# A change to a kernel

A Trainium2 kernel in raw Bass. Each change is traced through the code before it is run; then its result is given, and at the end why.

## The inputs

From the reference program:

~~~python
D_MODEL = 2048
BATCH = 1
SEQ = 256
DEPTH = 1
D_CONV = D_MODEL // 2
CONV_WIDTH = 3
N_HEADS = 16
N_KV_HEADS = 4
HEAD_DIM = 64
D_ATTN = N_HEADS * HEAD_DIM
D_KV = N_KV_HEADS * HEAD_DIM
WINDOW = 128
BLOCK = 128
ROPE_THETA = 10000.0
N_BRANCH = 2
D_FF = 5632
EPS = 1e-6
SPLIT_SIZES = (D_CONV, D_CONV, D_CONV, D_ATTN, D_KV, D_KV, D_MODEL, D_MODEL)
SPLIT_POINTS = tuple(int(p) for p in np.cumsum(SPLIT_SIZES)[:-1])
D_IN_PROJ = int(sum(SPLIT_SIZES))
D_MIX = D_MODEL
CONV_CH = D_MIX // 2
N_Q_HEADS = (D_MIX - CONV_CH) // HEAD_DIM
N_KV_HEADS_2 = 2
GQA_GROUP = N_Q_HEADS // N_KV_HEADS_2
ATTN_CH = N_Q_HEADS * HEAD_DIM
KV_CH = N_KV_HEADS_2 * HEAD_DIM
IN_COLS = 2 * CONV_CH + ATTN_CH + 2 * KV_CH
CONV_K = 31
ROT_DIM = HEAD_DIM // 4
ROPE_THETA_2 = 500000.0
N_KEYS = 128
N_EXPERTS = N_KEYS * N_KEYS
PEER_HEADS = 8
PEER_KEY_DIM = 256
PEER_HALF = PEER_KEY_DIM // 2
PEER_TOPK = 16
PEER_CHUNK = 128
_drawn_inputs = setup_inputs
def setup_inputs(seed=0):
    out = dict(first_inputs(seed))
    for name, value in second_inputs(seed + 1).items():
        if name != "x":
            out[name + "_2"] = value
    return out
def setup_inputs(seed=0):
    import zlib
    import numpy as np
    out = dict(_drawn_inputs(seed))
    spreads = {}
    factors = {'b_gate': 4.656,
     'sink_logits': 8.0,
     'norm1_g_2': 2.89,
     'conv_ln_g_2': 13.504,
     'conv_ln_b_2': 13.058,
     'q_norm_g_2': 7.602,
     'k_norm_g_2': 8.0,
     'attn_sinks_2': 164.902,
     'conv_dw_b_2': 6.001,
     'norm2_g_2': 5.788}
    for name, (base, spread) in spreads.items():
        noise = np.random.default_rng([zlib.crc32(name.encode()), seed]).standard_normal(out[name].shape)
        drawn = base * np.exp(spread * noise) if base else spread * noise
        out[name] = __import__('jax').numpy.asarray(drawn.astype(out[name].dtype))
    for name, factor in factors.items():
        out[name] = (out[name] * factor).astype(out[name].dtype)
    return out
~~~

## The kernel

This version passes the check below. Parts that the changes do not touch are left out, as marked.

~~~python
from contextlib import ExitStack
import numpy as np
import concourse.bass as bass
from concourse import mybir
F32 = mybir.dt.float32
F32R = mybir.dt.float32r
I32 = mybir.dt.int32
U32 = mybir.dt.uint32
ALU = mybir.AluOpType
ACT = mybir.ActivationFunctionType
AX = mybir.AxisListType
D = 2048
S = 256
EPS = 1e-6
NRAW = 5
NHI = 4
LOOK = 3
CONSTS = {}
PARAMS = {}
def _columns(table, sizes):
    at = 0
    for name, n in sizes:
        table[name] = (at, n)
# ... lines 24 to 30 stand in the diff
    c = np.zeros((128, N_CONST), np.float32)
    def put(name, a):
        at, n = CONSTS[name]
        c[:, at:at + n] = np.asarray(a, np.float32).reshape(128, n)
    put("ident", np.eye(128))
    put("mean", np.full((128, 128), 1.0 / 1024))
    q = np.arange(256).reshape(2, 128).T[:, :, None]
    k = np.arange(256)[None, None, :]
    put("mask1", np.where(np.abs(k - q) <= 128, 0.0, -1e30))
    put("mask2", np.where((k <= q) & (q - k < 128), 0.0, -1e30))
    inv = np.float32(10000.0) ** (-np.arange(32, dtype=np.float32) / np.float32(32))
    ang = (q.astype(np.float32) * inv[None, None, :]).astype(np.float32)
    put("cos", np.concatenate([np.cos(ang), np.cos(ang)], -1))
# ... lines 44 to 50 stand in the diff
        self.sem, self.n, self.queue, self.passed = sem, 0, [], {}
    def wait(self, *marks):
        for m in marks:
            if m is None:
                continue
            if isinstance(m, list):
                self.wait(*m)
                continue
            sem, value = m
            if self.passed.get(id(sem), 0) < value:
                self.passed[id(sem)] = value
                self.queue.append(lambda e, sem=sem, value=value: e.wait_ge(sem, value))
    def do(self, fn, *marks):
        self.wait(*marks)
        self.n += 1
        self.queue.append(lambda e: fn(e).then_inc(self.sem, 1))
        return (self.sem, self.n)
    def dma(self, fn, landing, *marks):
        self.wait(*marks)
        landing[1] += 16
        self.queue.append(lambda e: fn(e).then_inc(landing[0], 16))
        return (landing[0], landing[1])
    def run(self, e):
        for step in self.queue:
            step(e)
# ... lines 76 to 79 left out
def _program(nc, a, out, ctx):
    def sem(name):
        return ctx.enter_context(nc.semaphore(name))
    PE, DV, AC, PO, SP = [Engine(sem("s_" + n)) for n in ("pe", "dve", "act", "pool", "sp")]
    base = [16640]
    def at(name, shape, dt=F32, offset=None):
        size = 4 * int(np.prod(shape[1:]))
        if offset is None:
            offset = base[0]
            base[0] += (size + 31) // 32 * 32
            assert base[0] <= 229344, (name, base[0])
        return nc.alloc_sbuf_tensor_at(name, shape, dt, offset=offset)
    CONST = at("CONST", [128, N_CONST])
    PAR = at("PAR", [128, N_PARAM])
    SINK = at("SINK", [128, 2, 16])
    QKG = at("QKG", [128, 2, 64])
    SM = at("SM", [128, 256])
    ROT = at("ROT", [128, 12, 16])
# ... lines 98 to 103 stand in the diff
    HI = at("HI", [128, NHI, 1024], F32R)
    LO = at("LO", [128, NHI, 1024], F32R)
    XH = at("XH", [128, 16, S], F32R)
    XL = at("XL", [128, 16, S], F32R)
    FH = at("FH", [128, 16, S], F32R)
    FL = at("FL", [128, 16, S], F32R)
    arena = base[0]
    def over(name, shape, where, dt=F32):
        return at(name, shape, dt, offset=arena + where)
    K = 1024
    QT = over("QT", [128, 8, S], 0)
    KT = over("KT", [128, 4, S], 8 * K)
    V1 = over("V1", [128, 2, 256], 12 * K)
    GA = over("GA", [128, 16, S], 14 * K)
    GT = over("GT", [128, 4, S], 30 * K)
    AV = [over(f"AV{i}", [128, 4, S], 4 * K * i) for i in range(2)]
    GV = [over(f"GV{i}", [128, 4, S], 8 * K + 4 * K * i) for i in range(2)]
    GB1 = over("GB1", [128, D], 16 * K)
    QT2 = QT
    KT2 = over("KT2", [128, 2, S], 8 * K)
    V2 = over("V2", [128, 2, 128], 10 * K)
    PT2 = over("PT2", [128, 2, 16, 128], 11 * K)
    Z2 = over("Z2", [128, 2, 1280], 11 * K)
    KD2 = over("KD2", [128, 2, 2, 128], 21 * K)
    HP = over("HP", [128, 8, 286], 27 * K)
    SG = over("SG", [128, 4, S], 36 * K)
    SUB = over("SUB", [128, 2, 16, 128], 0)
    KEYT = over("KEYT", [128, 16, 128], 16 * K)
    QH = [over(f"QH{i}", [128, 4, S], 24 * K + 4 * K * i) for i in range(2)]
# ... lines 133 to 142 stand in the diff
    def const(name):
        o, n = CONSTS[name]
        return CONST[:, o:o + n]
    def par(name, i, n=1):
        o, _ = PARAMS[name]
        return PAR[:, o + i:o + i + n]
    ident = const("ident")
    def landing(name):
        return [sem(name), 0]
    l_x = landing("l_x")
    l_xt = [landing(f"l_x{t}") for t in range(2)]
# ... lines 154 to 160 stand in the diff
    m_x = [SP.dma(lambda e, t=t: e.dma_start(RES[:, t, :], xin[:, t, :]), l_xt[t]) for t in range(2)]
    m_const = SP.dma(lambda e: e.dma_start(CONST[:], a["consts"]), l_const)
    m_gb = SP.dma(lambda e: e.dma_start(GB[:], rows(a["norms"][0])), l_gb)
    m_par = PO.dma(lambda e: e.dma_start(PAR[:], a["params"]), l_par)
    for dst, src in ((SINK[:, 0, :], rows(a["sinks"][0])), (SINK[:, 1, :], rows(a["sinks"][1])),
                     (QKG[:, 0, :], rows(a["qkg"][0])), (QKG[:, 1, :], rows(a["qkg"][1])),
                     (POSI[:], a["pos"])):
        m_small = PO.dma(lambda e, dst=dst, src=src: e.dma_start(dst, src), l_small)
    units = []
    def add_units(name, groups, width=512):
        w = a[name]
        for g in groups:
            for u in range(w.shape[1]):
                units.append((w[g, u], 2 * width))
    add_units("w_in", [6, 7, 8, 2, 4, 0, 3, 5, 1, 9, 10, 11, 12])
    add_units("w_out_a", range(4))
    for g in range(4):
        add_units("w_in", [13 + g])
        add_units("w_o_attn", [g])
    add_units("w_mix_out", range(4))
    thirds = [range(0, 4), range(4, 8), range(8, 11)]
    for th in thirds:
        for q in th:
            add_units("ffn_w_up", [q, 11 + q])
        for g in range(4):
            for u in range(2 * th[0], 2 * th[-1] + 2):
                units.append((a["ffn_w_down"][g, u], 1024))
    add_units("w_in_2q", [0, 1])
    add_units("w_in_2kv", [0], 256)
    add_units("w_in_2c", [2, 0, 3, 1])
    for u0 in (4, 0):
# ... lines 192 to 198 stand in the diff
            while len(landed) <= min(i + NRAW - 1, len(units) - 1):
                j = len(landed)
                free = [hi_done[j - NRAW], lo_done[j - NRAW]] if j >= NRAW else None
                src, w = units[j]
                landed.append(SP.dma(lambda e, j=j, src=src, w=w: e.dma_start(RAW[:, j % NRAW, 0:w], src),
                                     l_raw[j % NRAW], free))
            w = units[i][1]
# ... lines 206 to 212 stand in the diff
    rate = [1]
    def advance(gens):
        while gens:
            try:
                next(gens[0])
                return
            except StopIteration:
                gens.pop(0)
    def step():
        advance(evacuations)
        for _ in range(rate[0]):
            advance(background)
    def settle():
        while evacuations:
            advance(evacuations)
    def flush():
        settle()
        while background:
            advance(background)
    groups = [0]
    acc_free = [None, None]
    def product(by_token, nk, xh, xl, ready, k0=0, width=512):
        pair = groups[0] % 2
        groups[0] += 1
        banks = [bank(2 * pair), bank(2 * pair + 1)]
        for u in range(nk // 2):
            if u == 3:
                settle()
            i = len(mm_done)
            prepare(i + LOOK)
            hi = HI[:, i % NHI, 0:2 * width].rearrange("p (k n) -> p k n", k=2)
            lo = LO[:, i % NHI, 0:2 * width].rearrange("p (k n) -> p k n", k=2)
            first, last = u == 0, u == nk // 2 - 1
            def fn(e, u=u, hi=hi, lo=lo, first=first, last=last):
                if by_token:
                    for t in range(2):
                        o = banks[t][:, 0:width]
                        for k in range(2):
                            x, y = (z[:, k0 + 2 * u + k, 128 * t:128 * t + 128] for z in (xh, xl))
                            f, l = first and k == 0, last and k == 1
                            e.matmul(o, x, hi[:, k, :], start=f, stop=False, skip_group_check=True)
                            e.matmul(o, x, lo[:, k, :], start=False, stop=False, skip_group_check=True)
                            m = e.matmul(o, y, hi[:, k, :], start=False, stop=l, skip_group_check=True)
                    return m
                for c in range(width // 128):
                    o = banks[c // 2][:, 256 * (c % 2):256 * (c % 2) + 256]
                    for k in range(2):
                        x, y = (z[:, k0 + 2 * u + k, :] for z in (xh, xl))
                        h, w = (z[:, k, 128 * c:128 * c + 128] for z in (hi, lo))
                        f, l = first and k == 0 and c % 2 == 0, last and k == 1 and c % 2 == 1
                        e.matmul(o, h, x, start=f, stop=False, skip_group_check=True)
                        e.matmul(o, h, y, start=False, stop=False, skip_group_check=True)
                        m = e.matmul(o, w, x, start=False, stop=l, skip_group_check=True)
                return m
            mm_done.append(PE.do(fn, hi_done[i], lo_done[i], acc_free[pair] if first else None,
                                 ready(k0 + 2 * u + 1)))
            step()
        return pair, banks, mm_done[-1]
    t_next = [0]
    t_free = [None] * 4
    def spare():
        i = t_next[0] % 4
        t_next[0] += 1
        return i, bank(4 + i), t_free[i]
    def rstd(ss, inv_n, v, y, m):
        m1 = DV.do(lambda e: e.tensor_scalar(v, ss, inv_n, EPS, ALU.mult, ALU.add), m)
        m2 = DV.do(lambda e: e.reciprocal(y, v), m1)
        m3 = AC.do(lambda e: e.activation(y, y, ACT.Sqrt), m2)
        m4 = DV.do(lambda e: e.tensor_tensor(ss, y, y, ALU.mult), m3)
        m5 = DV.do(lambda e: e.tensor_tensor(ss, ss, v, ALU.mult), m4)
        m6 = DV.do(lambda e: e.tensor_scalar(ss, ss, -0.5, 1.5, ALU.mult, ALU.add), m5)
        return DV.do(lambda e: e.tensor_tensor(y, y, ss, ALU.mult), m6)
# ... lines 285 to 300 left out
    def normed(parts, gb, m_g, free):
        y, m_y = scale_of(parts, m_ssq[0])
        m_un, marks, reads = {}, [], []
# ... lines 304 to 307 left out
        for q in range(4):
# ... lines 309 to 311 left out
            for t in range(2):
                i, b, fr = spare()
                def fn(e, q=q, t=t, b=b):
                    for j in range(4):
                        c = 128 * (4 * q + j)
                        m = e.transpose(b[:, 128 * j:128 * j + 128], UN[:, t, c:c + 128], ident)
                    return m
                m = PE.do(fn, m_un[q, t], fr, m_const)
                src = b.rearrange("p (k s) -> p k s", k=4)
# ... lines 321 to 328 left out
    def split(dh, dl, src, *m):
        mh = AC.do(lambda e: e.activation(dh, src, ACT.Copy), *m)
        ml = DV.do(lambda e: e.tensor_tensor(dl, src, dh.bitcast(F32), ALU.subtract), mh, *m)
        return [mh, ml]
    def two(b):
        return b.rearrange("p (c s) -> p c s", c=2)
    def attention(nkv, q_tok, k_tok, v_tok, qt_, kt_, sc, pt, mask, sink, at0, m_in, res_box):
        per = 8 // nkv
        m_q, m_k = [], []
        for t in range(2):
            for g in range(2):
                i, b, fr = spare()
                def fn(e, t=t, g=g, b=b):
                    for j in range(4):
                        c = 128 * (4 * g + j)
                        m = e.transpose(b[:, 128 * j:128 * j + 128], q_tok[:, t, c:c + 128], ident)
                    return m
# ... lines 346 to 351 left out
            i, b, fr = spare()
            def fn(e, t=t, b=b):
                for j in range(nkv):
                    m = e.transpose(b[:, 128 * j:128 * j + 128], k_tok[:, t, j, :], ident)
                return m
# ... lines 357 to 364 left out
        for qt in range(2):
            m_s = []
            for hh in range(4):
                for r in range(2):
                    i, b, fr = spare()
                    def fn(e, hh=hh, r=r, b=b, qt=qt):
                        for j in range(2):
                            h = 2 * hh + j
                            m = e.matmul(b[:, 256 * j:256 * j + 256],
                                         qt_[64 * r:64 * r + 64, h, 128 * qt:128 * qt + 128],
                                         kt_[64 * r:64 * r + 64, h // per, :], start=True, stop=True,
                                         skip_group_check=True)
                        return m
# ... lines 378 to 407 left out
            for g in range(4):
                for kb in range(2):
                    i, b, fr = spare()
                    def fn(e, g=g, kb=kb, b=b):
                        for j in range(4):
                            m = e.transpose(b[:, 128 * j:128 * j + 128], sc[:, 4 * g + j, 128 * kb:128 * kb + 128],
                                            ident)
                        return m
                    m = PE.do(fn, fr, m_n[g])
                    d = pt[:, kb, 4 * g:4 * g + 4, :]
                    src = b.rearrange("p (k s) -> p k s", k=4)
# ... lines 419 to 426 left out
            for half in range(2):
                i, b, fr = spare()
                def fn(e, half=half, b=b):
                    for h0 in range(4 * half, 4 * half + 4, per):
                        kv = h0 // per
                        c = 128 * (h0 - 4 * half)
                        for r in range(2):
                            for kb in range(2):
                                rhs = pt[:, kb, 2 * h0:2 * h0 + 2 * per, :].rearrange(
                                    "p (h r) s -> p r h s", r=2)[:, r]
                                m = e.matmul(b[64 * r:64 * r + 64, c:c + 128 * per],
                                             v_tok[:, kb, 64 * kv:64 * kv + 64], rhs,
                                             start=kb == 0, stop=kb == 1, skip_group_check=True)
                    return m
# ... lines 441 to 451 left out
    x_ready, m_un, m_un_read = normed(1, GB, m_gb, None)
# ... lines 453 to 459 left out
    def rope(dst, src, t, nh, m):
# ... lines 461 to 463 left out
        before = m_rope[-1] if m_rope else None
        m1 = DV.do(lambda e: e.tensor_tensor(dst, src, c, ALU.mult), m, m_un_read)
        m2 = DV.do(lambda e: e.tensor_tensor(w[:, :, 0:32], src[:, :, 32:64],
                                             s[:, :, 0:32].to_broadcast([128, nh, 32]), ALU.mult), before)
        m3 = DV.do(lambda e: e.tensor_tensor(w[:, :, 32:64], src[:, :, 0:32],
# ... lines 469 to 471 left out
    for g in range(2):
        pair, banks, m = product(True, 16, XH, XL, x_ready)
        free = []
        for t in range(2):
            r, _ = rope(q_tok[:, t, 512 * g:512 * g + 512].rearrange("p (h d) -> p h d", d=64),
                        banks[t].rearrange("p (h d) -> p h d", d=64), t, 8, m)
            free.append(r)
        acc_free[pair] = free
    pair, banks, m = product(True, 16, XH, XL, x_ready)
    free = []
    for t in range(2):
        r, w = rope(k_tok[:, t, :, 0:64], banks[t][:, 0:256].rearrange("p (h d) -> p h d", d=64), t, 4, m)
        m_rope.append(DV.do(lambda e, t=t: e.tensor_copy(k_tok[:, t, :, 64:128], k_tok[:, t, :, 0:64]), w))
        free += [r, AC.do(lambda e, t=t, b=banks[t]: e.activation(V1[:, t, :], b[:, 256:512], ACT.Copy), m, r)]
    acc_free[pair] = free
# ... lines 487 to 491 left out
    CT = GB[:, 0:1024].rearrange("p (c s) -> p c s", c=4)
    PR = GB[:, 1024:2048].rearrange("p (c s) -> p c s", c=4)
# ... lines 494 to 500 left out
    for half in range(2):
        pair, banks, m = product(False, 16, XH, XL, x_ready)
        acc_free[pair] = m_ct = [AC.do(lambda e, i=i, b=banks[i]: e.activation(CT[:, 2 * i:2 * i + 2, :], two(b),
                                                                              ACT.Copy), m, m_y) for i in range(2)]
        pair, banks, m = product(False, 16, XH, XL, x_ready)
        acc_free[pair] = m_pr = [DV.do(lambda e, i=i, b=banks[i]: e.tensor_tensor(
            PR[:, 2 * i:2 * i + 2, :], two(b), CT[:, 2 * i:2 * i + 2, :], ALU.mult), m, m_ct, m_y) for i in range(2)]
        m_cv = []
        for c in range(4):
            ct = 4 * half + c
            m1 = AC.do(lambda e, c=c, ct=ct: e.activation(CT[:, c, :], PR[:, c, :], ACT.Copy,
                                                          scale=par("cw1", 3 * ct + 1)), m_pr, m_par)
            m_cv.append(taps(CT[:, c, :], PR[:, c, :], "cw1", ct, m1))
        pair, banks, m = product(False, 16, XH, XL, x_ready)
        acc_free[pair] = m_b = [DV.do(lambda e, i=i, b=banks[i]: e.tensor_tensor(
            CT[:, 2 * i:2 * i + 2, :], two(b), CT[:, 2 * i:2 * i + 2, :], ALU.mult), m, m_cv) for i in range(2)]
# ... lines 517 to 526 left out
        pair, banks, m = product(False, 16, XH, XL, x_ready)
        acc_free[pair] = gate(GA[:, 4 * g:4 * g + 4, :], g, banks, m, 0)
# ... lines 529 to 531 left out
        pair, banks, m = product(False, 8, FH, FL, lambda k: y_conv[(k - 8) // 4], k0=8)
        acc_free[pair] = [DV.do(lambda e, i=i, b=banks[i], d=GA[:, 4 * g + 2 * i:4 * g + 2 * i + 2, :]:
                                e.tensor_tensor(d, two(b), d, ALU.mult), m, m_ga[g]) for i in range(2)]
# ... lines 535 to 538 left out
    for g in range(4):
        pair, banks, m = product(False, 16, XH, XL, x_ready)
        m_g = gate(GT[:], g, banks, m, 16, m_gt)
        acc_free[pair] = m_g
# ... lines 543 to 547 left out
        pair, banks, m = product(False, 8, FH, FL, lambda k: [box1[0], box1[1]])
# ... lines 549 to 551 left out
        acc_free[pair] = m_1
        d = GA[:, 4 * g:4 * g + 4, :]
        m_gt = DV.do(lambda e, d=d: e.tensor_tensor(d, d, GT[:], ALU.add), m_1, m_ya[g])
# ... lines 555 to 561 left out
    def residual(banks, m, g, last, *more):
        marks = []
        for t in range(2):
            d = RES[:, t, 512 * g:512 * g + 512]
            r = DV.do(lambda e, d=d, b=banks[t]: e.tensor_tensor(d, b, d, ALU.add), m, *more)
            marks.append(r)
            if last:
                squares(d, t, g, UN[:, t, 512 * g:512 * g + 512], r, un_free)
        return marks
    for g in range(4):
        pair, banks, m = product(True, 16, XH, XL, lambda k: mix_ready[k // 4])
        acc_free[pair] = residual(banks, m, g, True, m_x)
    m_x_read = mm_done[-1]
    x_ready, m_un, m_un_read = normed(4, GB, m_gb, m_x_read)
# ... lines 576 to 578 left out
    def centred(pair, dst, banks, c0, m, free, then):
        marks = []
        acc_free[pair] = marks
        for b in range(2):
            srcs = [(c, two(banks[b])[:, c % 2, :]) for c in (2 * b, 2 * b + 1)]
            for c, src in srcs:
                m1 = AC.do(lambda e, c=c, src=src: e.activation(dst[:, c, :], src, ACT.Identity,
# ... lines 586 to 591 left out
    m_down = m_y_read
    n_ff = 0
    for n, th in enumerate(thirds):
        act_ready = []
# ... lines 596 to 612 left out
        m_down = mm_done[-1]
# ... lines 614 to 620 left out
    x_ready, m_un, m_un_read = normed(4, GB1, m_gb1, m_x_read)
# ... lines 622 to 629 left out
        m = DV.do(lambda e, t=t: e.tensor_scalar(rot[0][:, t, :], const("invf"), SM[:, 14 + t:15 + t], None,
                                                 ALU.mult), m, m_const)
# ... lines 632 to 641 left out
    PI_ = 3.1415925
    m1 = DV.do(lambda e: e.tensor_scalar(rot[0], rot[0], PI_, -PI_, ALU.min, ALU.max), m)
    m2 = DV.do(lambda e: e.tensor_scalar(rot[2], rot[2], PI_, -PI_, ALU.min, ALU.max), m)
# ... lines 645 to 649 left out
    for g in range(3):
        w = 512 if g < 2 else 256
        pair, banks, m = product(True, 16, XH, XL, x_ready, width=w)
        free = []
# ... lines 654 to 659 left out
        acc_free[pair] = free
    m_bi_read = free
    m_qk = []
    for t in range(2):
# ... lines 664 to 678 left out
        ms = [DV.do(lambda e, o=o, r=r, f=f: e.tensor_tensor(o, r, f, ALU.mult), m, m_sin, m_cos)
              for o, r, f in ((w4[0], r1, c), (w4[1], r2, s), (w4[2], r2, c), (w4[3], r1, s))]
        m1 = DV.do(lambda e, r1=r1, w4=w4: e.tensor_tensor(r1, w4[0], w4[1], ALU.subtract), ms)
        m2 = DV.do(lambda e, r2=r2, w4=w4: e.tensor_tensor(r2, w4[2], w4[3], ALU.add), ms)
        kz = Z2[:, t, 1024:1152].rearrange("p (k d) -> p k d", k=2)
        m3 = [DV.do(lambda e, t=t, j=j, kz=kz: e.tensor_copy(KD2[:, t, :, 64 * j:64 * j + 64], kz), m1, m2)
              for j in range(2)]
        m4 = AC.do(lambda e, t=t: e.activation(V2[:, t, :], Z2[:, t, 1152:1280], ACT.Copy), z_done[t])
# ... lines 687 to 691 left out
    rate[0] = 2
    CV = GB[:].rearrange("p (c s) -> p c s", c=8)
# ... lines 694 to 706 left out
    def causal_pool(c, m_h):
# ... lines 708 to 710 left out
        for k in range(1, 31):
            mk = PO.do(lambda e, k=k: e.tensor_scalar(w[k % 2], HP[:, c, k:k + S], par("cw2", 31 * c + k), 0.0,
                                                      ALU.mult, ALU.add), pool_sum[k % 2])
            m_cv[c] = pool_sum[k % 2] = PO.do(lambda e, k=k: e.tensor_tensor(CV[:, c, :], CV[:, c, :], w[k % 2],
                                                                            ALU.add), mk, m_cv[c])
    pool_sum = [None, None]
    m_h = None
    for half in range(2):
        pair, banks, m = product(False, 16, XH, XL, x_ready)
        acc_free[pair] = m_sg = [AC.do(lambda e, c=c, half=half, banks=banks: e.activation(
            SG[:, c, :], two(banks[c // 2])[:, c % 2, :], ACT.Sigmoid, bias=par("b2", 8 + 4 * half + c)), m, m_h,
            arena_free) for c in range(4)]
        pair, banks, m = product(False, 16, XH, XL, x_ready)
        m_h = [DV.do(lambda e, c=c, half=half, banks=banks: e.scalar_tensor_tensor(
            out=HP[:, 4 * half + c, 30:286], in0=two(banks[c // 2])[:, c % 2, :], scalar=par("b2", 4 * half + c),
            in1=SG[:, c, :], op0=ALU.add, op1=ALU.mult), m, m_sg) for c in range(4)]
        acc_free[pair] = m_h
        if half == 0:
            causal_pool(0, m_h)
            causal_pool(1, m_h)
            background.append(causal([2, 3], m_h))
        else:
            causal_pool(4, m_h)
            background.append(causal([5, 6, 7], m_h))
    m_x_read = mm_done[-1]
    while 1 not in box2:
        step()
    box1["pt_read"] = box2["sc_free"]
    un_free.append(box2["sc_free"])
    rate[0] = 1
    for g in range(4):
        pair, banks, m = product(True, 8, FH, FL, lambda k: [box2[0], box2[1]], k0=8)
        acc_free[pair] = residual(banks, m, g, False, m_res)
    flush()
    i, b, fr = spare()
    mu = b[:, 0:S]
    HV = HP[:].rearrange("p c s -> p (c s)")[:, 0:2048].rearrange("p (c s) -> p c s", c=8)
    def summed(o, src):
        def fn(e):
            for c in range(8):
                m = e.matmul(o, const("mean"), src[:, c, :], start=c == 0, stop=c == 7)
            return m
        return fn
    m = PE.do(summed(mu, CV), fr, m_cv)
    m = DV.do(lambda e: e.tensor_tensor(CV, CV, mu.unsqueeze(1).to_broadcast([128, 8, S]), ALU.subtract), m)
    t_free[i] = m_c = m
    m = AC.do(lambda e: e.activation(HV, CV, ACT.Square), m)
    i, b, fr = spare()
    var = b[:, 0:S]
    m = PE.do(summed(var, HV), fr, m)
    vv, yy = SG[:, 0, :], SG[:, 1, :]
    m = DV.do(lambda e: e.tensor_copy(SG[:, 2, :], var), m)
    t_free[i] = m
    m = rstd(SG[:, 2, :], 1.0, vv, yy, m)
    m = DV.do(lambda e: e.tensor_tensor(CV, CV, yy.unsqueeze(1).to_broadcast([128, 8, S]), ALU.mult), m)
    conv_ready = []
    for half in range(2):
        ms = [AC.do(lambda e, c=c: e.activation(HV[:, c, :], CV[:, c, :], ACT.Silu, bias=par("lnb", c),
                                                scale=par("lng", c)), m) for c in range(4 * half, 4 * half + 4)]
        conv_ready.append(split(FH[:, 4 * half:4 * half + 4, :], FL[:, 4 * half:4 * half + 4, :],
                                HV[:, 4 * half:4 * half + 4, :], ms, m_down))
    m_gb = SP.dma(lambda e: e.dma_start(GB[:], rows(a["norms"][4])), l_gb, ms)
    m_keys = SP.dma(lambda e: e.dma_start(KEYT[:], a["keys"]), l_keys, box2["pt_read"], ms)
    for g in range(4):
        pair, banks, m = product(True, 8, FH, FL, lambda k: conv_ready[k // 4])
        acc_free[pair] = residual(banks, m, g, True, m_res)
    x_ready, m_un, m_un_read = normed(4, GB, m_gb, m_x_read)
    NEG = -3.0e38
    chosen = [None, None]
    def best(v, idx, s, m):
        m = DV.do(lambda e: e.max(v[:, 0:8], s), m)
        ma = DV.do(lambda e: e.max_index(idx[:, 0:8], v[:, 0:8], s), m)
        m = DV.do(lambda e: e.match_replace(s, v[:, 0:8], s, NEG), m, ma)
        m = DV.do(lambda e: e.max(v[:, 8:16], s), m)
        return DV.do(lambda e: e.max_index(idx[:, 8:16], v[:, 8:16], s), m, ma)
    last_choice = [None]
# ... lines 787 to 797 stand in the diff
        for i in range(4):
            m_i.append(best(v16[:, 16 * i:16 * i + 16], i16[:, 16 * i:16 * i + 16], SUB[:, t, 4 * g + i, :],
                            [m_sub[t][g], before, m_un]))
            yield
        m = DV.do(lambda e: e.tensor_copy(f16, i16), m_i)
        sh = [128, 16, 16]
        ms = []
        for h in range(2):
            cand = CAND[:, h]
            m_c = DV.do(lambda e, h=h, cand=cand: e.tensor_tensor(
                cand, v16[:, 32 * h:32 * h + 16].unsqueeze(2).to_broadcast(sh),
                v16[:, 32 * h + 16:32 * h + 32].unsqueeze(1).to_broadcast(sh), ALU.add), m_i)
            ms.append(best(vals[:, 16 * h:16 * h + 16], cidx[:, 16 * h:16 * h + 16],
                           cand.rearrange("p i k -> p (i k)"), m_c))
            yield
        v2 = vals.rearrange("p (h k) -> p h k", k=16)
        m1 = DV.do(lambda e: e.tensor_tensor(dd, v2, v2[:, :, 0:1].to_broadcast([128, 2, 16]), ALU.subtract), ms)
        m_e = AC.do(lambda e: e.activation(dd, dd, ACT.Exp), m1)
        for p, (op, n) in enumerate(((ALU.logical_shift_right, 4), (ALU.bitwise_and, 15))):
# ... lines 817 to 833 stand in the diff
        last_choice[0] = [m_x2, m_gate]
        if g == 3:
# ... lines 836 to 842 stand in the diff
        acc_free[pair] = m_qh = [AC.do(lambda e, i=i, qh=qh, b=banks[i]: e.activation(
            qh[:, 2 * i:2 * i + 2, :], two(b), ACT.Copy), m, qh_free[g % 2], box2["pt_read"], conv_ready)
            for i in range(2)]
        for t in range(2):
            i, b, fr = spare()
            def fn(e, g=g, t=t, b=b, qh=qh):
                for j in range(4):
                    m = e.matmul(b[:, 128 * j:128 * j + 128], qh[:, j, 128 * t:128 * t + 128], KEYT[:, 4 * g + j, :],
                                 start=True, stop=True, skip_group_check=True)
                return m
            m = PE.do(fn, fr, m_qh, m_keys)
            qh_free[g % 2] = m
            d = SUB[:, t, 4 * g:4 * g + 4, :]
            t_free[i] = DV.do(lambda e, b=b, d=d: e.tensor_copy(d, b.rearrange("p (k s) -> p k s", k=4)), m,
# ... lines 857 to 915 stand in the diff
    def _(e):
        SP.run(e)
    @block.gpsimd
    def _(e):
        PO.run(e)
    @block.scalar
    def _(e):
        AC.run(e)
    @block.vector
    def _(e):
        DV.run(e)
    @block.tensor
    def _(e):
        PE.run(e)
def _units(w, width=512):
    k, n = w.shape
    return np.ascontiguousarray(w.reshape(k // 256, 2, 128, n // width, width).transpose(3, 0, 2, 1, 4)).reshape(
        n // width, k // 256, 128, 2 * width)
def _columns_of(v):
    v = v.reshape(v.shape[:-1] + (v.shape[-1] // 128, 128))
    return np.moveaxis(np.moveaxis(v, -1, 0), -1, 1).reshape(128, -1)
def kernel(**inputs):
    import concourse.bacc as _bacc
    from concourse.bass_utils import run_bass_kernel_spmd as _run
    g = {k: np.asarray(v) for k, v in inputs.items()}
    w2 = g["w_in_2"]
    d = {
        "x": g["x"].reshape(S, D),
        "consts": constants(),
        "params": np.concatenate([
            _columns_of(g["conv_a_w"][0]), _columns_of(g["ffn_conv_w"][0]), _columns_of(g["ffn_conv_b"][0]),
            _columns_of(g["b_gate"][0]), _columns_of(g["b_in_2"][:2048]), _columns_of(g["conv_dw_w_2"]),
            _columns_of(g["conv_dw_b_2"]), _columns_of(g["conv_ln_g_2"]), _columns_of(g["conv_ln_b_2"])], axis=1),
        "norms": np.stack([g["norm_mix_g"][0], g["norm_ffn_g"][0], g["norm_final_g"], g["norm1_g_2"],
                           g["norm2_g_2"]]),
        "sinks": np.stack([g["sink_logits"][0], g["attn_sinks_2"]]),
        "qkg": np.stack([g["q_norm_g_2"], g["k_norm_g_2"]]),
        "pos": g["positions_2"].reshape(2, 128).T,
        "b_qkv_2": g["b_in_2"][2048:],
        "w_in": _units(g["w_in"][0]),
        "w_out_a": _units(g["w_out_a"][0]),
        "w_o_attn": _units(g["w_o_attn"][0]),
        "w_mix_out": _units(g["w_mix_out"][0]),
        "ffn_w_up": _units(g["ffn_w_up"][0]),
        "ffn_w_down": _units(g["ffn_w_down"][0]),
        "w_in_2q": _units(w2[:, 2048:3072]),
        "w_in_2kv": _units(w2[:, 3072:], 256),
        "w_in_2c": _units(w2[:, :2048]),
# ... lines 964 to 971 stand in the diff
    for name, v in d.items():
        v = np.ascontiguousarray(v)
        arrays[f"in_{name}"] = v
        a[name] = nc.dram_tensor(f"in_{name}", v.shape, mybir.dt.from_np(v.dtype), kind="ExternalInput").ap()
    out = nc.dram_tensor("out_0", (S, D), F32, kind="ExternalOutput").ap()
    program(nc, a, out)
    r = _run(nc, [arrays], core_ids=[0])
    return r.results[0]["out_0"].reshape(1, S, D)
~~~

## The check

Each version is built for the chip and then run in the instruction-level simulator with its race detector on. The run must end, and the outputs must be finite and agree with the reference within bounds. A version can fail by a data race, a semaphore race, a deadlock, NaN or inf, wrong values, a read of memory that it has not written, or a refusal by the build. The simulator fills memory that was never written with NaN and refuses most reads of bytes that still belong to an earlier tile.

## Change 1, to the kernel above

~~~diff
--- before.py
+++ after.py
@@ -24,7 +24,7 @@
         at += n
     return at
 N_CONST = _columns(CONSTS, [("ident", 128), ("mean", 128), ("mask1", 512), ("mask2", 512), ("cos", 128),
-                            ("sin", 128), ("invf", 8), ("iota", 16)])
+                            ("sin", 128), ("invf", 8), ("iota", 128)])
 N_PARAM = _columns(PARAMS, [("cw1", 24), ("fw", 264), ("fb", 88), ("bg", 32), ("b2", 16), ("cw2", 248), ("cb2", 8),
                             ("lng", 8), ("lnb", 8)])
 def constants():
@@ -44,7 +44,7 @@
     put("sin", np.concatenate([-np.sin(ang), np.sin(ang)], -1))
     invf = np.float32(500000.0) ** (-np.arange(0, 16, 2, dtype=np.float32) / np.float32(16))
     put("invf", np.tile(invf, (128, 1)))
-    put("iota", np.tile(np.arange(16), (128, 1)))
+    put("iota", np.tile(np.arange(128), (128, 1)))
     return c
 class Engine:
     def __init__(self, sem):
@@ -98,6 +98,7 @@
     POSI = at("POSI", [128, 2], I32)
     RES = at("RES", [128, 2, D])
     UN = at("UN", [128, 2, D])
+    gb_at = base[0]
     GB = at("GB", [128, D])
     ring0 = base[0]
     RAW = at("RAW", [128, NRAW, 1024])
@@ -133,10 +134,12 @@
     CAND = GB[:].rearrange("p (h i k) -> p h i k", i=16, k=16)
     CANE = over("CANE", [128, 2, 16, 16], 32 * K)
     assert arena + 40 * K <= 229344, arena
-    NG = (arena - ring0) // (8 * K)
-    G = at("G", [128, NG, D], offset=ring0)
-    TK = at("TK", [128, 3, 384], offset=arena + 32 * K + 2 * K)
-    HID = at("HID", [128, 2, 128], offset=arena + 16 * K)
+    TK = over("TK", [128, 3, 384], 34 * K)
+    GM = [UN[:].rearrange("p t (k s) -> p (t k) s", s=S), over("GM1", [128, 16, S], 0)[:],
+          over("GM2", [128, 16, S], 16 * K)[:]]
+    HB = over("HB", [128, 4, S], 32 * K)
+    GOH = over("GOH", [128, 2, 2, 8, 32], 36 * K, F32R)
+    OH2 = at("OH2", [128, 2, 8, 128], F32R, offset=gb_at)
     PS = ctx.enter_context(nc.psum_tensor("PS", [128, 4096], F32))
     def bank(i):
         return PS[:, 512 * i:512 * i + 512]
@@ -154,7 +157,6 @@
     l_const, l_par, l_small, l_gb, l_gb1, l_keys, l_out = [landing("l_" + n) for n in
                                                       ("const", "par", "small", "gb", "gb1", "keys", "out")]
     l_raw = [landing(f"l_raw{i}") for i in range(NRAW)]
-    l_g = [landing(f"l_g{i}") for i in range(NG)]
     def rows(v, n=128):
         return v.partition_broadcast(n)
     xin = a["x"].rearrange("(t p) d -> p t d", p=128)
@@ -192,7 +194,12 @@
         for g in range(4):
             units.extend((a["w_out_2"][g, u0 + u], 1024) for u in range(4))
     add_units("peer_w_q", range(4))
+    for c in range(8):
+        add_units("peer_ut", range(4 * c, 4 * c + 4))
+        for g in range(4):
+            units.extend((a["peer_v"][g, 8 * c + u], 1024) for u in range(8))
     landed, hi_done, lo_done, mm_done = [], [], [], []
+    lows = [DV]
     def prepare(n):
         while len(hi_done) <= min(n, len(units) - 1):
             i = len(hi_done)
@@ -206,7 +213,7 @@
             raw, hi, lo = RAW[:, i % NRAW, 0:w], HI[:, i % NHI, 0:w], LO[:, i % NHI, 0:w]
             used = mm_done[i - NHI] if i >= NHI else None
             hi_done.append(AC.do(lambda e, raw=raw, hi=hi: e.activation(hi, raw, ACT.Copy), landed[i], used))
-            lo_done.append(DV.do(lambda e, raw=raw, hi=hi, lo=lo: e.tensor_tensor(
+            lo_done.append(lows[0].do(lambda e, raw=raw, hi=hi, lo=lo: e.tensor_tensor(
                 lo, raw, hi.bitcast(F32), ALU.subtract), hi_done[i], landed[i], used))
     background = []
     evacuations = []
@@ -787,11 +794,11 @@
     def choose(t, g):
         T = TK[:, t, :]
         dd = T[:, 32 * g:32 * g + 32].rearrange("p (h k) -> p h k", k=16)
-        ex = T[:, 128 + 32 * g:160 + 32 * g].bitcast(I32)
+        halves = [T[:, 128 * p + 32 * g:128 * p + 32 * g + 32] for p in (1, 2)]
         W = TK[:, 2, :]
         v16, i16, f16 = W[:, 0:64], W[:, 64:128].bitcast(U32), W[:, 128:192]
         vals, cidx, sel = W[:, 192:224], W[:, 224:256].bitcast(U32), W[:, 256:288].bitcast(U32)
-        self_, both, sm = W[:, 288:320], W[:, 320:352], W[:, 352:354]
+        self_, sm = W[:, 288:320], W[:, 352:354]
         f4 = f16.rearrange("p (h s k) -> p h s k", s=2, k=16)
         before = last_choice[0]
         m_i = []
@@ -817,17 +824,14 @@
             m1 = DV.do(lambda e, op=op, n=n: e.tensor_scalar(sel, cidx, n, None, op), ms, m1)
             m1 = DV.do(lambda e: e.tensor_copy(self_, sel), m1)
             w = self_.unsqueeze(2).to_broadcast([128, 32, 16])
-            io = const("iota").unsqueeze(1).to_broadcast([128, 32, 16])
+            io = const("iota")[:, 0:16].unsqueeze(1).to_broadcast([128, 32, 16])
             c3 = CANE[:].rearrange("p h k m -> p (h k) m")
             m1 = DV.do(lambda e, w=w, io=io, c3=c3: e.tensor_tensor(c3, io, w, ALU.is_equal), m1)
             m1 = DV.do(lambda e, p=p: e.tensor_tensor(CANE[:], CANE[:], f4[:, :, p, :].unsqueeze(2).to_broadcast(
                 [128, 2, 16, 16]), ALU.mult), m1, m)
-            dst = both if p == 0 else self_
-            m1 = DV.do(lambda e, dst=dst, c3=c3: e.tensor_reduce(dst, c3, AX.X, ALU.add), m1)
+            m1 = DV.do(lambda e, p=p, c3=c3: e.tensor_reduce(halves[p], c3, AX.X, ALU.add), m1)
             yield
-        m1 = DV.do(lambda e: e.scalar_tensor_tensor(out=both, in0=both, scalar=128.0, in1=self_, op0=ALU.mult,
-                                                    op1=ALU.add), m1)
-        m_x2 = DV.do(lambda e: e.tensor_copy(ex, both), m1)
+        m_x2 = m1
         m1 = DV.do(lambda e: e.tensor_reduce(sm, dd, AX.X, ALU.add), m_e)
         m1 = DV.do(lambda e: e.reciprocal(sm, sm), m1)
         m_gate = DV.do(lambda e: e.tensor_tensor(dd, dd, sm.unsqueeze(2).to_broadcast([128, 2, 16]), ALU.mult), m1)
@@ -836,7 +840,8 @@
             chosen[t] = [m_x2, m_gate]
     m_sub = [[], []]
     qh_free = [None, None]
-    rate[0] = 1
+    rate[0] = 3
+    lows[0] = PO
     for g in range(4):
         pair, banks, m = product(False, 16, XH, XL, x_ready)
         qh = QH[g % 2]
@@ -857,59 +862,126 @@
                               conv_ready, box2["pt_read"], box2[1])
             m_sub[t].append(t_free[i])
         if g < 3:
-            background.append(choose(0, g))
+            background.extend(choose(t, g) for t in range(2))
     m_keys_read = m
-    m_mm_end = mm_done[-1]
+    background.extend(choose(t, 3) for t in range(2))
+    o, _ = CONSTS["mask1"]
+    TAB = CONST[:, o:o + 1024].rearrange("p (i s) -> p i s", i=4)
+    m_tab = []
+    def tables():
+        for t in range(2):
+            i, b, fr = spare()
+            def fn(e, t=t, b=b):
+                for j in range(3):
+                    m = e.transpose(b[:, 128 * j:128 * j + 128], TK[:, t, 128 * j:128 * j + 128], ident)
+                return m
+            m = PE.do(fn, fr, chosen)
+            c = slice(128 * t, 128 * t + 128)
+            tmp = GOH[:, t, 0, 0:4, :].rearrange("p a b -> p (a b)")
+            m1 = DV.do(lambda e, b=b, c=c: e.tensor_copy(TAB[:, 0:2, c], b[:, 128:384].rearrange(
+                "p (i s) -> p i s", i=2)), m)
+            m2 = DV.do(lambda e, b=b, tmp=tmp: e.tensor_copy(tmp, b[:, 0:128]), m, arena_read[0])
+            m3 = DV.do(lambda e, tmp=tmp, c=c: e.tensor_copy(TAB[:, 2, c], tmp.bitcast(F32)), m2)
+            m4 = DV.do(lambda e, b=b, tmp=tmp, c=c: e.tensor_tensor(TAB[:, 3, c], b[:, 0:128], tmp.bitcast(F32),
+                                                                    ALU.subtract), m2)
+            t_free[i] = [m1, m2, m4]
+            m_tab.extend([m1, m3, m4])
+            arena_read[0] = [m, arena_read[0]]
+            yield
+    arena_read = [None]
+    gm_read = [[m_un_read], [], []]
+    gm_ready = [None] * 8
+    oh_read = [None, None]
+    EQ = PAR[:, 0:256].rearrange("p (t k) -> p t k", t=8)
+    def gates(r, spread):
+        marks = []
+        for blk in range(32):
+            k, ts = blk % 2, slice(8 * blk, 8 * blk + 8)
+            m_oh = DV.do(lambda e, k=k, ts=ts: e.tensor_tensor(
+                OH2[:, k], const("iota").unsqueeze(1).to_broadcast([128, 8, 128]),
+                TAB[:, 1, ts].unsqueeze(2).to_broadcast([128, 8, 128]), ALU.is_equal), m_tab, oh_read[k])
+            m = DV.do(lambda e, ts=ts: e.tensor_tensor(
+                EQ, const("iota")[:, 32 * r:32 * r + 32].unsqueeze(1).to_broadcast([128, 8, 32]),
+                TAB[:, 0, ts].unsqueeze(2).to_broadcast([128, 8, 32]), ALU.is_equal), m_tab)
+            ms = [DV.do(lambda e, k=k, ts=ts, j=j: e.tensor_tensor(
+                GOH[:, k, j], EQ, TAB[:, 2 + j, ts].unsqueeze(2).to_broadcast([128, 8, 32]), ALU.mult), m, oh_read[k])
+                for j in range(2)]
+            if k == 0:
+                i, b, fr = spare()
+            def fn(e, k=k, b=b):
+                for j in range(8):
+                    o = b[:, 256 * k + 32 * j:256 * k + 32 * j + 32]
+                    e.matmul(o, OH2[:, k, j, :], GOH[:, k, 0, j, :], start=True, stop=False, skip_group_check=True)
+                    m = e.matmul(o, OH2[:, k, j, :], GOH[:, k, 1, j, :], start=False, stop=True,
+                                 skip_group_check=True)
+                return m
+            m_pe = oh_read[k] = PE.do(fn, m_oh, ms, fr if k == 0 else None)
+            if k:
+                src = b.rearrange("p (t k) -> p k t", k=32)
+                for c in range(2):
+                    slot = (2 * r + c) % 3
+                    t_free[i] = AC.do(lambda e, c=c, slot=slot, src=src, blk=blk: e.activation(
+                        GM[slot][:, :, 8 * blk - 8:8 * blk + 8], src[:, 16 * c:16 * c + 16, :], ACT.Copy), m_pe,
+                        gm_read[slot])
+                marks = t_free[i]
+            for _ in range(spread):
+                yield
+        gm_ready[2 * r] = gm_ready[2 * r + 1] = marks
+    m_down = mm_done[-1]
+    hb_free = None
+    staged = [None] * 4
+    def weighted(c, j, m, src, down):
+        gm = GM[c % 3][:, 4 * j:4 * j + 4, :]
+        m = DV.do(lambda e, gm=gm, src=src: e.tensor_tensor(src, src, gm, ALU.mult), m, gm_ready[c])
+        gm_read[c % 3].append(m)
+        return split(FH[:, 4 * j:4 * j + 4, :], FL[:, 4 * j:4 * j + 4, :], src, m, down)
+    def hidden(pair, banks, m, c, j, down, act_ready):
+        nonlocal hb_free
+        acc_free[pair] = m1 = [AC.do(lambda e, i=i: e.activation(HB[:, 2 * i:2 * i + 2, :], two(banks[i]), ACT.Gelu),
+                                     m, hb_free) for i in range(2)]
+        yield
+        hb_free = weighted(c, j, m1, HB[:], down)
+        act_ready.append(hb_free)
+    for c in range(8):
+        act_ready = []
+        if c == 0:
+            for j in range(4):
+                pair, banks, m = product(False, 16, XH, XL, x_ready)
+                acc_free[pair] = staged[j] = [AC.do(lambda e, i=i, j=j, b=banks[i]: e.activation(
+                    GM[2][:, 4 * j + 2 * i:4 * j + 2 * i + 2, :], two(b), ACT.Gelu), m, m_keys_read) for i in range(2)]
+                if j == 0:
+                    while background:
+                        advance(background)
+                    arena_read[0] = [chosen[0], chosen[1]]
+                    gm_read[1] = [chosen[0], chosen[1]]
+                    for _ in tables():
+                        pass
+                    background.append(gates(0, 1))
+                    rate[0] = 2
+            flush()
+            lows[0] = DV
+            rate[0] = 1
+            hb_free = arena_read[0]
+            for j in range(4):
+                act_ready.append(weighted(0, j, staged[j], GM[2][:, 4 * j:4 * j + 4, :], m_down))
+                gm_read[2].extend(act_ready[-1])
+        else:
+            if c % 2:
+                if c < 7:
+                    gm_read[(c + 2) % 3] = list(gm_read[(c + 2) % 3])
+                    background.append(gates((c + 1) // 2, 3))
+            for j in range(4):
+                pair, banks, m = product(False, 16, XH, XL, x_ready)
+                evacuations.append(hidden(pair, banks, m, c, j, m_down, act_ready))
+        for g in range(4):
+            pair, banks, m = product(True, 16, FH, FL, lambda k: act_ready[k // 4])
+            acc_free[pair] = m_r = residual(banks, m, g, False, m_un)
+            if c == 7:
+                m_st = SP.dma(lambda e, g=g: e.dma_start(
+                    out.rearrange("(t p) d -> p t d", p=128)[:, :, 512 * g:512 * g + 512],
+                    RES[:, :, 512 * g:512 * g + 512]), l_out, m_r)
+        m_down = mm_done[-1]
     assert len(mm_done) == len(units)
-    flush()
-    background.append(choose(0, 3))
-    flush()
-    background.extend(choose(1, g) for g in range(4))
-    XP, YP = PS[:, 0:2048], PS[:, 2048:4096]
-    row_done = []
-    n_row = [0]
-    def gather(table, t, s):
-        i = n_row[0]
-        n_row[0] += 1
-        idx = TK[:, t, 128 + s:129 + s].bitcast(I32)
-        free = row_done[i - NG] if i >= NG else [m_mm_end, m_keys_read, chosen[0]]
-        return i % NG, PO.dma(lambda e: e.indirect_dma_start(
-            out=G[:, i % NG, :], out_offset=None, in_=a[table],
-            in_offset=bass.IndirectOffsetOnAxis(ap=idx, axis=0)), l_g[i % NG], free, chosen[t])
-    order = [(tab, t, s) for t in range(2) for tab in ("u", "v") for s in range(128)]
-    queued = []
-    m_xp = m_out = None
-    hid = HID
-    m_last = None
-    for n, (tab, t, s) in enumerate(order):
-        while len(queued) <= min(n + NG - 1, len(order) - 1):
-            tb, tt, ss_ = order[len(queued)]
-            if chosen[tt] is None:
-                flush()
-            queued.append(gather({"u": "peer_u", "v": "peer_v"}[tb], tt, ss_))
-        slot, m_g = queued[n]
-        row = G[:, slot, :]
-        if tab == "u":
-            if s == 0:
-                m_xp = DV.do(lambda e, t=t: e.tensor_copy(XP, UN[:, t, :]), m_un, m_mm_end, m_sub, m_last)
-            row_done.append(DV.do(lambda e, t=t, s=s, row=row: e.tensor_tensor_reduce(
-                row, row, XP, 1.0, 0.0, ALU.mult, ALU.add, hid[:, t, s:s + 1]), m_g, m_xp))
-            if s == 127:
-                m = AC.do(lambda e, t=t: e.activation(hid[:, t, :], hid[:, t, :], ACT.Gelu), row_done[-1])
-                m_a = DV.do(lambda e, t=t: e.tensor_tensor(hid[:, t, :], hid[:, t, :], TK[:, t, 0:128], ALU.mult), m,
-                            chosen[t])
-        elif s == 0:
-            m_last = DV.do(lambda e, t=t, row=row: e.tensor_scalar(YP, row, hid[:, t, 0:1], None, ALU.mult), m_g,
-                           m_a, m_out, [f for f in t_free])
-            row_done.append(m_last)
-        else:
-            m_last = DV.do(lambda e, t=t, s=s, row=row: e.scalar_tensor_tensor(
-                out=YP, in0=row, scalar=hid[:, t, s:s + 1], in1=YP, op0=ALU.mult, op1=ALU.add), m_g, m_last)
-            row_done.append(m_last)
-            if s == 127:
-                m_out = DV.do(lambda e, t=t: e.tensor_tensor(UN[:, t, :], YP, RES[:, t, :], ALU.add), m_last, m_xp)
-                m_st = SP.dma(lambda e, t=t: e.dma_start(out[128 * t:128 * t + 128, :], UN[:, t, :]), l_out, m_out)
-        step()
     SP.wait(m_st)
     block = ctx.enter_context(nc.Block())
     @block.sync
@@ -964,8 +1036,8 @@
         "w_out_2": _units(g["w_out_2"]),
         "peer_w_q": _units(g["peer_w_q_2"]),
         "keys": g["peer_sub_keys_2"].transpose(3, 0, 1, 2).reshape(128, 16, 128),
-        "peer_u": g["peer_u_2"],
-        "peer_v": g["peer_v_2"],
+        "peer_ut": _units(g["peer_u_2"].T),
+        "peer_v": _units(g["peer_v_2"]),
     }
     nc = _bacc.Bacc("TRN2", target_bir_lowering=False, num_devices=1)
     arrays, a = {}, {}
~~~

### Trace

1. Hunks in order.
 - `iota` grows 16→128 columns; `put` follows. CONST becomes wider.
 - `gb_at` records the offset of GB.
 - G and HID go. TK keeps its offset, now written `over(…, 34*K)`. GM (UN, arena 0, arena 16K), HB (32K), GOH (36K) and OH2 (on GB) are added.
 - The `l_g` semaphores go.
 - Weight units `peer_ut` and `peer_v` are added, and `lows` chooses the engine for LO.
 - `choose` stores two index halves in TK instead of one int32 index.
 - `rate[0] = 3`, `lows[0] = PO`, and `choose` is queued for both t.
 - The tail is replaced by `tables`, `gates`, `weighted`, `hidden` and eight chunks of products. XP/YP, the gathers and their waits go.
 - Host arrays: `peer_ut` and `peer_v` in unit form.

2. Space. N_CONST = 128+128+512+512+128+128+8+128 = 1672, so 6688 bytes; 16640+6688 = 23328. PAR 696·4 = 2784 → 26112. SINK 128, QKG 512, SM 1024, ROT 768, POSI 32 → 28576. RES and UN 16384 each → 61344, which is `gb_at`+0. GB 8192 → 69536. RAW 20480 → 90016. HI and LO 32768 → 122784. XH, XL, FH, FL 65536 → 188320 = arena. arena + 40960 = 229280, under 229344 by 64 bytes. The space check closes.

3. Unit counts. `peer_ut` has 32 column groups of 8 units; each product with nk=16 uses 8. Per chunk there are 4·8 up units and 4·8 down units, matching `product(False, 16…)` four times and `product(True, 16…)` four times. The final assert on `len(mm_done)` closes for this part.

4. `lows[0] = PO`. LO is written on GpSimd from RAW and HI, all in SBUF; no PSUM operand. The mark is a PO mark, and both PE and the RAW reload wait on `lo_done`. This closes.

5. `choose`. `halves` holds TK[:, t, 128p+32g …] for p in 1, 2, so the three 128-column parts of T hold gates, first index and second index. W is TK[:, 2]. `before` orders reuse of W between calls, since it holds DVE marks of the last call and DVE counts are cumulative. Generators run one after another through `gens[0]`. This closes.

6. Arena overlays. GM2 (16K–32K) lies on KEYT and QH; `staged` waits `m_keys_read`, the last PE read of both. GM1 (0–16K) lies on SUB; `gm_read[1] = [chosen[0], chosen[1]]` orders it. OH2 lies on GB/CAND; it is written after `m_tab`, which follows `chosen`. These close.

7. TK against GOH. Does the new GOH at 36K share bytes with TK while TK is live? TK starts at arena+34816. One row is 384·4 = 1536 bytes. TK[:,0] is 34816–36352, TK[:,1] is 36352–37888, TK[:,2] is 37888–39424. GOH starts at 36864 and runs 4096 bytes. So GOH starts at element (36864−36352)/4 = 128 of TK[:,1].

8. Who touches those bytes in `tables()`? For t=0, `tmp = GOH[:, t, 0, 0:4, :]` is 128 elements, bytes 36864–37376. That is exactly TK[:, 1, 128:256], the first-half indices of tokens 128–255. The write is `m2 = DV.do(… e.tensor_copy(tmp, b[:, 0:128]), m, arena_read[0])`.

9. The reader of those bytes is the PE transpose of t=1: `e.transpose(b…, TK[:, t, 128 * j:…], ident)` with j=1. It is issued as `PE.do(fn, fr, chosen)`. `fr` is an older mark of another spare bank and `chosen` is already met, so nothing makes it wait for, or precede, `m2` of t=0.

10. The other direction: does `m2` wait for the t=1 transpose? Its waits are `m`, the t=0 transpose, and `arena_read[0]`, which at t=0 is `[chosen[0], chosen[1]]`. `arena_read[0] = [m, arena_read[0]]` is set after the emissions of t=0, so only t=1 benefits. Both directions are unordered: PE reads and VectorE writes the same SBUF bytes. The Trainium skill's overview states that the engines run in parallel and are ordered only by semaphores. The for-loop over `tables()` places no wait between the two passes either.

11. For t=1, `tmp` is at 36864+2048 = 38912–39424, columns 256–384 of W, dead after `chosen`. No fault there.

12. EQ. EQ is rewritten each block with only `m_tab`, while the previous block's two GOH multiplies on the same VectorE read it. `m_oh` waits for PE of two blocks before, which does not cover them. Both are on one in-order engine with an instruction between; whether the detector objects is not shown. First write of EQ covers cw1 and most of fw, used long before.

13. `gates` spread. At c=1 `gates(1, 3)` is queued; 32 blocks × 3 yields need 97 calls to finish. Chunk 1 has 64 steps at `rate[0] = 1`. `hidden` for c=2, j=0 calls `weighted` at step 74, before the 74th background call, with 73 done: blocks 0–24 emitted, so GM[2] holds new gates for tokens 0–191 only, and `gm_ready[2]` is still None.

14. Is step 13 also a race? The multiply waits for the Gelu mark `m`, issued on ScalarE after the copies of block 23, and later copies wait for `gm_read[2]`, which already holds the multiply's mark. Ordered, so chunk 2 reads stale values for tokens 192–255: wrong values, certain, but later than `tables`. Chunks 4 and 6 repeat it.

15. Weighing. The unordered TK/GOH pair is met first, in `tables()` during chunk 0, and follows from fixed byte offsets on every schedule. The stale gates come second, as wrong values. The EQ reuse is only possible. The forecast is a data race between the t=1 transpose's read of TK[:, 1, 128:256] and the t=0 write of `tmp`.

Verdict before the run: it fails with a data race (chance of passing: 3 in 100).

### Result

The version failed with a data race.

~~~text
RaceCondition: Single-core race (core 0)
WRITE(GOH_92) without proper synchronization with prior op READ(TK_88) which is PE instruction #12273, but this WRITE is only synchronized with PE instructions through #12271.
Prior Instruction I-28795 :  PE Matmult out=[dt.float32@PS_set+3712:[[4096, 128], [1, 128]]] in=[dt.float32@CONST_49_set:[[1672, 128], [1, 128]], dt.float32@TK_88_set+512:[[1152, 128], [1, 128]]] start_tensor_calc=True stop_tensor_calc=True is_transpose=True tile_size=(128, 128) tile_position=(0, 0) 
Current Instruction I-12477 : DVE TensorCopy wait:S[s_dve]>=1683 out=[dt.float32r@GOH_92_set:[[1024, 128], [1, 128]]] in=[dt.float32@PS_set+3072:[[4096, 128], [1, 128]]]  update:S[s_dve]++1
~~~

## Trying a fix

Steps 7 to 10 found it: PE #12273 reads TK_88+512, which is TK[:, 1, 128:256], while the copy to `tmp` is ordered only through #12271. A repair can take staging bytes outside both transposed rows. Steps 12 and 13 name the EQ and gate-table slips, mended too.

~~~diff
--- before.py
+++ after.py
@@ -878,5 +878,5 @@
             m = PE.do(fn, fr, chosen)
             c = slice(128 * t, 128 * t + 128)
-            tmp = GOH[:, t, 0, 0:4, :].rearrange("p a b -> p (a b)")
+            tmp = GOH[:, 1, 0, 4 * t:4 * t + 4, :].rearrange("p a b -> p (a b)")
             m1 = DV.do(lambda e, b=b, c=c: e.tensor_copy(TAB[:, 0:2, c], b[:, 128:384].rearrange(
                 "p (i s) -> p i s", i=2)), m)
@@ -896,4 +896,5 @@
     def gates(r, spread):
         marks = []
+        ms = oh_read[1]
         for blk in range(32):
             k, ts = blk % 2, slice(8 * blk, 8 * blk + 8)
@@ -903,5 +904,5 @@
             m = DV.do(lambda e, ts=ts: e.tensor_tensor(
                 EQ, const("iota")[:, 32 * r:32 * r + 32].unsqueeze(1).to_broadcast([128, 8, 32]),
-                TAB[:, 0, ts].unsqueeze(2).to_broadcast([128, 8, 32]), ALU.is_equal), m_tab)
+                TAB[:, 0, ts].unsqueeze(2).to_broadcast([128, 8, 32]), ALU.is_equal), m_tab, ms)
             ms = [DV.do(lambda e, k=k, ts=ts, j=j: e.tensor_tensor(
                 GOH[:, k, j], EQ, TAB[:, 2 + j, ts].unsqueeze(2).to_broadcast([128, 8, 32]), ALU.mult), m, oh_read[k])
@@ -970,5 +971,5 @@
                 if c < 7:
                     gm_read[(c + 2) % 3] = list(gm_read[(c + 2) % 3])
-                    background.append(gates((c + 1) // 2, 3))
+                    background.append(gates((c + 1) // 2, 2))
             for j in range(4):
                 pair, banks, m = product(False, 16, XH, XL, x_ready)
~~~

The two staging areas become arena bytes 38912–39424, dead columns of W, and 39424–39936, past TK; neither is transposed. Each EQ write now waits for the previous readers. With a spread of 2, `gates` finishes in 65 calls, before the next chunk's first multiply at step 74. No space or count changes. The remaining risk is an overlay whose readers stand in left-out lines, or a numeric fault hidden until now; a pass is more likely. Chance of passing: 77 in 100.

The patched version passed the check.

The run confirms that no race remains and the outputs agree; the patched version was not run on a chip. The new `tmp` offsets cure the reported race. The patch gives up the three-yield spacing of the later `gates` calls, and each first EQ write of a later `gates` call waits on PE through `oh_read[1]`. The run does not show whether the EQ wait or the new spacing was needed, since neither was tested alone.

## Why change 1 failed

Bytes that one engine still reads may be written by another only behind a semaphore wait on that read or on something ordered after it. The rule comes from the message and the Trainium skill's overview. Before the change TK was read by no PE transpose and GOH did not exist.

The second fault has its own rule: a mark taken from `gm_ready` orders nothing until its generator has stored it, so the last block must be emitted before `weighted` runs.

A chip is exposed too: a copy that came first would put gates where the t=1 transpose expects indices (not run).

The trace in hindsight. Steps 7 to 10 decided the outcome, and they hold.

The second fault of steps 13 and 14 recounts from the code, but no run reached it alone. In the patched version a spread of 2 gives 32·2 yields and needs 65 calls, within the 73 made before the first multiply of the next chunk. The EQ doubt of step 12 is not settled by the message or by the passing run, because the patched version adds the wait.

To carry over. When a loop reads a buffer on one engine and writes scratch laid over that buffer on another, compute the byte ranges for every trip. Either keep the scratch off the bytes that later trips still read, or make the write wait for those reads.
